# A change to a kernel

A Trainium2 kernel in Tile. Each change is traced through the code before it is run; then its result is given, and at the end why.

## The inputs

From the reference program:

~~~python
D_MODEL = 1024
BATCH = 1
SEQ = 128
DEPTH = 2
DEC_BATCH = 1
DEC_SEQ = 1024
PAST_LEN = 256
GRID_W = 64
N_EV = (DEPTH + 1) // 2
N_OD = DEPTH // 2
D_FF = 4 * D_MODEL
ALPHA = (2.0 * DEPTH) ** 0.25
BETA = (8.0 * DEPTH) ** -0.25
LN_EPS = 1e-5
RMS_EPS = 1e-6
Q_BLOCK = 128
ROPE_THETA = 10000.0
HY_DIM = D_MODEL // 2
HY_ORDER = 2
HY_SHORT = 3
HY_BANDS = 16
HY_EMB = 2 * HY_BANDS + 1
HY_FILT_HID = 64
HY_DECAY_MIN = 3.0
HY_DECAY_MAX = 15.0
MLA_HEADS = 8
MLA_NOPE = 64
MLA_ROPE = 32
MLA_V = 64
MLA_Q_RANK = 256
MLA_KV_RANK = 128
CV_DIM = D_MODEL // 2
CV_WIDTH = 31
GQA_HEADS = 8
GQA_KV_HEADS = 2
GQA_HD = 64
EV_SPLITS = (3 * HY_DIM, 3 * HY_DIM + MLA_Q_RANK, 3 * HY_DIM + MLA_Q_RANK + MLA_KV_RANK)
EV_IN = EV_SPLITS[2] + MLA_ROPE
EV_OUT = HY_DIM + MLA_HEADS * MLA_V
OD_SPLITS = (2 * CV_DIM, 2 * CV_DIM + GQA_HEADS * GQA_HD, 2 * CV_DIM + (GQA_HEADS + GQA_KV_HEADS) * GQA_HD)
OD_IN = OD_SPLITS[2] + GQA_KV_HEADS * GQA_HD
~~~

The reference program's inputs, by name, type and shape:

~~~text
x_prompt: float32 [1, 128, 1024]
x_sample: float32 [1, 1024, 1024]
cache_mla_ckv: float32 [1, 1, 256, 128]
cache_mla_krope: float32 [1, 1, 256, 32]
cache_gqa_k: float32 [1, 1, 256, 2, 64]
cache_gqa_v: float32 [1, 1, 256, 2, 64]
c: float32 [1, 1024]
c_ctx: float32 [1024]
ev_w_in: float32 [1, 1024, 1952]
hy_conv_w: float32 [1, 3, 1536]
hy_conv_b: float32 [1, 1536]
hy_filt_w1: float32 [1, 33, 64]
hy_filt_b1: float32 [1, 64]
hy_filt_w2: float32 [1, 64, 64]
hy_filt_b2: float32 [1, 64]
hy_filt_w3: float32 [1, 64, 2048]
hy_sin_freq: float32 [1, 64]
hy_decay: float32 [1, 2048]
hy_skip: float32 [1, 2, 512]
mla_q_norm_g: float32 [1, 256]
mla_w_uq: float32 [1, 256, 768]
mla_kv_norm_g: float32 [1, 128]
mla_w_ukv: float32 [1, 128, 1024]
ev_w_out: float32 [1, 1024, 1024]
od_w_in: float32 [1, 1024, 1792]
cv_dw_w: float32 [1, 31, 512]
cv_dw_b: float32 [1, 512]
cv_ln_g: float32 [1, 512]
cv_ln_b: float32 [1, 512]
gqa_q_norm_g: float32 [1, 64]
gqa_k_norm_g: float32 [1, 64]
od_w_out: float32 [1, 1024, 1024]
ada_w: float32 [2, 1024, 6144]
ada_b: float32 [2, 6144]
ln_g: float32 [2, 2, 1024]
ln_b: float32 [2, 2, 1024]
mlp_w1: float32 [2, 1024, 4096]
mlp_b1: float32 [2, 4096]
mlp_w2: float32 [2, 4096, 1024]
mlp_b2: float32 [2, 1024]
~~~

## The kernel

This version passes the check below. Parts that the changes do not touch are left out, as marked.

~~~python
import math
from collections import deque
from itertools import chain
import numpy as np
import concourse.bass as bass
import concourse.tile as tile
from concourse import mybir
from concourse.masks import make_identity
F32 = mybir.dt.float32
F32R = mybir.dt.float32r
AF = mybir.ActivationFunctionType
ALU = mybir.AluOpType
AX = mybir.AxisListType
D = 1024
NS = 1024
NP = 128
NT = NS + NP
# ... lines 18 to 20 left out
CW = 31
# ... lines 22 to 26 left out
GQA_SCALE = 64.0 ** -0.5
CHUNKS = ((0, 384), (384, 384), (768, 256))
KEYS = PAST + NS
# ... lines 30 to 43 stand in the diff
def _round_r(x):
    b = np.ascontiguousarray(x, np.float32).view(np.uint32).astype(np.uint64)
    b = (b + 0x7FF + ((b >> 12) & 1)) & 0xFFFFF000
    return b.astype(np.uint32).view(np.float32)
def _hl(x64):
    h = _round_r(x64.astype(np.float32))
    low = _round_r((x64 - h.astype(np.float64)).astype(np.float32))
    return h, low
# ... lines 52 to 60 left out
def constants():
# ... lines 62 to 71 left out
    for cs, fn in enumerate((np.cos, np.sin)):
        for r in range(2):
            for i in range(12):
                k = reps[r] if i < 8 else partners[r]
                ti = tl[i] if i < 8 else tl[i - 4]
                m = fn(np.pi * (2 * k[None, :] + 1) * ti[:, None] / 2048.0)
                fd[cs, r, :, i, 0], fd[cs, r, :, i, 1] = _hl(m)
# ... lines 79 to 88 stand in the diff
        for ab, sgn in enumerate((1.0, -1.0)):
            for par in range(2):
                for j in range(2):
                    tt = 2 * (128 * j + p) + par
# ... lines 93 to 97 left out
        h, low = _hl(row)
        zr[0, q], zr[1, q], zr[2, q] = h, h, low
        def ca(tt, sgn):
# ... lines 101 to 112 stand in the diff
    pi = np.zeros((128, 2, 2, 128), np.float32)
    for cs, fn in enumerate((np.cos, np.sin)):
        pd[:, cs, 0], pd[:, cs, 1] = _hl(fn(th))
        pi[:, cs, 0], pi[:, cs, 1] = _hl(fn(th.T) / 128.0)
    c["pdft"] = pd
    c["pinv"] = pi
    def rope(r):
        n = np.arange(NS)
        inv = 10000.0 ** (-np.arange(0, r, 2, dtype=np.float64) / r)
# ... lines 122 to 137 left out
    cond = np.stack([f["c"][0], f["c_ctx"]], 0)
# ... lines 139 to 182 left out
OUTS = {
    "y": (NT, D),
    "o_ckv": (NP, 128),
    "o_kr": (NP, 32),
# ... lines 187 to 292 stand in the diff
    def free(self):
        for b in self.bufs:
            b.free()
class Ring:
    def __init__(self, bufs, n):
        self.bufs, self.i = bufs, -1
        self.views = [(b, n * j) for b in bufs for j in range(b.n // n)]
    def get(self):
        self.i = (self.i + 1) % len(self.views)
        return self.views[self.i]
    def free(self):
        for b in self.bufs:
            b.free()
class Banks:
    def __init__(self, ap):
        self.ap, self.clock = ap, 0
        self.time = [0] * 8
    def get(self, k=1, among=range(8)):
        best = None
        for i in range(0, 9 - k):
            ts = self.time[i : i + k]
            if None in ts or i not in among or i + k - 1 not in among:
                continue
            if best is None or max(ts) < best[0]:
                best = (max(ts), i)
        if best is None:
            raise RuntimeError("no banks")
        for i in range(best[1], best[1] + k):
            self.time[i] = None
        return Bank(self, best[1], k)
    def put(self, b):
        for i in range(b.i, b.i + b.k):
            self.clock += 1
            self.time[i] = self.clock
class Bank:
    def __init__(self, banks, i, k):
        self.banks, self.i, self.k = banks, i, k
    def __call__(self, n=512, j=0, o=0, p=slice(None)):
        return self.banks.ap[p, self.i + j, o : o + n]
    def wide(self, n):
        return self.banks.ap[:, self.i : self.i + self.k].rearrange("p a b -> p (a b)")[:, :n]
    def view(self, n):
        return self.banks.ap[:, self.i : self.i + self.k, :n]
# ... lines 336 to 347 stand in the diff
        nc.vector.memset(self.ones, 1.0)
        self.small = cp.tile([128, 256], F32, name="small")
        self.small_i = 0
# ... lines 351 to 359 stand in the diff
        self.tt(low.r(n)[p], src, h.r(n)[p], ALU.subtract, eng=eng)
        return h, low
# ... lines 362 to 367 left out
    def ld(self, out, in_):
        self.nc.sync.dma_start(out=out, in_=in_)
    def load(self, ap, n, top=False):
        b = self.fa(n, top)
        out = b.f(n)
        if len(ap.shape) == 3:
            out = out.rearrange("p (a b) -> p a b", a=ap.shape[1])
        self.ld(out, ap)
        return b
    def load_split(self, ap, n):
        raw = self.load(ap, n)
        out = self.split(raw.f(n), n)
        raw.free()
        return out
    def misc(self, n, name):
        return self.cp.tile([128, n], F32, name=name)
    def mm(self, out, lhsT, rhs, start, stop):
        self.nc.tensor.matmul(out, lhsT, rhs, start=start, stop=stop)
    def mm3(self, out, lh, ll, rh, rl, start, stop):
        self.mm(out, lh, rh, start, False)
        self.mm(out, lh, rl, False, False)
        self.mm(out, ll, rh, False, stop)
    def tr(self, out, in_):
        self.nc.tensor.transpose(out, in_, self.ident)
    def tt(self, out, a, b, op, eng=None):
        (eng or self.nc.vector).tensor_tensor(out=out, in0=a, in1=b, op=op)
    def ts(self, out, a, s1, op0, s2=None, op1=None, eng=None):
        kw = {} if op1 is None else dict(op1=op1)
        (eng or self.nc.vector).tensor_scalar(out=out, in0=a, scalar1=s1, scalar2=s2, op0=op0, **kw)
    def stt(self, out, a, s, b, op0, op1):
        self.nc.vector.scalar_tensor_tensor(out=out, in0=a, scalar=s, in1=b, op0=op0, op1=op1)
    def act(self, out, in_, func, **kw):
        self.nc.scalar.activation(out=out, in_=in_, func=func, **kw)
    def cpy(self, out, in_):
        self.nc.scalar.copy(out=out, in_=in_)
# ... lines 403 to 405 left out
        self.ts(e, mean, eps, ALU.add, eng=g)
        self.tt(out, e, self.nhalf[:, :n], ALU.pow, eng=g)
    def spare(self, n=None):
        while self.later and n != 0:
            if next(self.later[0], self) is self:
                self.later.popleft()
            elif n is not None:
                n -= 1
    def ada_setup(self):
        nc, A = self.nc, self.A
# ... lines 416 to 418 left out
        self.act(e, c, AF.Exp, scale=-1.0)
# ... lines 420 to 427 left out
        nc, A = self.nc, self.A
# ... lines 429 to 433 left out
        bank = self.bk.get()
        for hf in range(2):
# ... lines 436 to 450 left out
        src = b2().rearrange("p (b i r) -> p i b r", b=4, i=4)[:, :, :, 0:2]
# ... lines 452 to 458 left out
        for _ in self.ada_steps(l, g):
            pass
    def mcol(self, l, q, f, cond):
        return self.modT[l][:, 2 * q + f // 4, f % 4, cond : cond + 1]
# ... lines 463 to 469 left out
    def bcast(self, ap, n):
        b = self.fa(n)
        self.ld(b.f(n), ap.to_broadcast([128, n]))
# ... lines 473 to 495 stand in the diff
            self.tr(bank(128, o=128 * j), xs[j])
        if f % 4 == 0:
            H.bufs.append(self.ra(3072))
        hh, hl = (H.bufs[-1].r(384, 768 * (f % 4) + 384 * i) for i in range(2))
        t = self.fa(384)
        for cond, (a, b) in enumerate(((0, 384),) if c < 2 else ((0, 256), (256, 384))):
            sc, sh = self.mcol(l, 3 * s + 1, f, cond), self.mcol(l, 3 * s, f, cond)
# ... lines 503 to 508 left out
    def h_chunk(self, l, s, c, xt):
        H = Chunk()
# ... lines 511 to 524 left out
        wh, wl = self.load_split(wap, 1024)
# ... lines 526 to 534 left out
        nc, A = self.nc, self.A
# ... lines 536 to 538 left out
        w2 = self.load_rows(A["fw2"], 128)
        cols = self.misc(3, "fcol")
        self.ld(cols, A["fcol"])
        src, wt, kk = z, w1, 33
# ... lines 543 to 573 left out
        nc, A = self.nc, self.A
# ... lines 575 to 590 left out
        ab = {}
# ... lines 592 to 676 left out
    def inproj_hyena(self, H):
        nc, A = self.nc, self.A
# ... lines 679 to 682 left out
        for t in range(12):
# ... lines 684 to 701 left out
            if t < 4:
                nc.gpsimd.memset(y.f(2, 1025), 0.0)
                self.Z.append(y)
# ... lines 705 to 712 stand in the diff
        for j in range(9):
            bank = self.bk.get()
            for k in range(8):
                hh, hl = (v[:, 128 * (j % 3) : 128 * (j % 3) + 128] for v in H[k][j // 3])
                self.mm3(bank(w), hh, hl, W[k][0].r(w), W[k][1].r(w), k == 0, k == 7)
            evac(j, bank)
# ... lines 719 to 747 stand in the diff
            pts = []
            for ct in ct2:
                z = self.Z[ct]
# ... lines 751 to 772 left out
            s3 = self.ra(256)
            nc.vector.tensor_copy(out=s3.r(256)[0:3], in_=b(256)[0:3])
            b.free()
            for x in pts:
# ... lines 777 to 784 stand in the diff
                self.ld(sp.f().rearrange("p (a b) -> p a b", a=4), self.spec[n][q, :, :, 256 * hf : 256 * hf + 256])
                bs = []
                for ab in range(2):
                    src = ab if ke else 1 - ab
                    b = self.bk.get()
                    for par in range(2):
# ... lines 791 to 802 stand in the diff
                    self.cpy(ob.f(256, 256 * i), bs[i](256, o=256))
                for i in range(2):
                    self.tt(abx.f(256, 256 * i), bs[i](256), ob.f(256, 256 * i), ALU.add)
                    self.tt(abp.f(256, 256 * i), bs[i](256), ob.f(256, 256 * i), ALU.subtract)
# ... lines 807 to 876 stand in the diff
            for b, nm in ((pd, "pdft"), (pi, "pinv")):
                g.dma_start(out=b.r(), in_=A[nm].rearrange("p c s k -> p (c s k)"))
            b = self.bk.get()
            for ct in range(4):
# ... lines 881 to 883 left out
            cs = []
# ... lines 885 to 891 left out
            hr, hi = sp.f(512), sp.f(512, 512)
# ... lines 893 to 915 left out
            for ct in range(4):
                self.tr(b(128, o=128 * ct), yt.f(128, 128 * ct))
            yt.free()
            for ct in range(4):
                self.hy_gate(n, ct, 1027, 128, b(128, o=128 * ct), skip)
# ... lines 921 to 941 stand in the diff
            self.ld(self.yd[0][ct][:, 0:1024], z.f(1024, 1))
            self.ld(self.yd[0][ct][:, 1024:1152], z.f(128, 1027))
            z.free()
    def hy_gate(self, n, ct, o, w, y, skip):
        x = self.load(self.xd[4 * n + ct][:, o : o + w], w)
        t = self.fa(w)
        z = self.Z[ct].f(w, o)
        self.stt(t.f(w), z, skip[:, 4 * n + ct : 4 * n + ct + 1], y, ALU.mult, ALU.add)
# ... lines 950 to 1016 stand in the diff
            g.memset(h.f(KEYS_ALL)[96:97], 1.0)
        pads = [self.fa(96) for _ in range(2)]
        for p in pads:
            g.memset(p.f(96)[:, 0:64], 0.0)
        def put_ck(bank, n, o):
            self.cpy(ck[0].r(n, o), bank(n))
            self.tt(ck[1].r(n, o), bank(n), ck[0].r(n, o), ALU.subtract)
            bank.free()
        def put_kr(bank, n, o):
            for i, (h, low) in enumerate(self.K):
                hs, ls = h.r(n, o)[64:96], low.r(n, o)[64:96]
                self.cpy(hs, bank(n)[64:96])
                self.tt(ls, bank(n)[64:96], hs, ALU.subtract)
            bank.free()
        b, b2 = self.bk.get(), self.bk.get()
        for j in range(2):
            self.tr(b(128, o=128 * j), cckv.f(128, 128 * j))
            nc.vector.tensor_copy(out=pads[j].f(32, 64), in_=ckr.f(32, 32 * j))
            self.tr(b2(128, o=128 * j)[0:96], pads[j].f(96))
        put_ck(b, 256, 0)
        put_kr(b2, 256, 0)
# ... lines 1038 to 1056 stand in the diff
            b = self.bk.get(1, MISCB)
            self.mm3(b(n), wh.r(128, 128 * pr), wl.r(128, 128 * pr), ck[0].r(n, o), ck[1].r(n, o), True, True)
            for i in range(2):
                h, low = self.K[2 * (pr % 2) + i]
                src = b(n)[64 * i : 64 * i + 64]
# ... lines 1062 to 1064 left out
    def mla_values(self, gr, ck, wkv):
        wh, wl = wkv
# ... lines 1067 to 1081 left out
        for _ in range(2):
# ... lines 1083 to 1195 left out
        for _ in prep(units[0], qs):
# ... lines 1197 to 1274 left out
        for pair in self.K:
# ... lines 1276 to 1290 left out
        self.tt(x.f(), x.f(), lg.f(), ALU.mult, eng=nc.gpsimd)
        self.tt(x.f(), x.f(), lb.f(), ALU.add, eng=nc.gpsimd)
        return x
    def out_proj(self, l, xsrc):
        nc, A = self.nc, self.A
        W = [self.load_split(A["w_out"][l, k], 1024) for k in range(8)]
# ... lines 1297 to 1328 left out
        for h, low in W:
# ... lines 1330 to 1334 left out
    def stream(self, raws, parts, eng=None):
        def get(ap, a=1):
            b, o = raws.get()
            raw = b.f(1024, o)
            self.ld(raw.rearrange("p (a n) -> p a n", a=a) if a > 1 else raw, ap)
            h, low = (b.r(1024, o) for b, o in (parts.get(), parts.get()))
            self.cpy(h, raw)
            self.tt(low, raw, h, ALU.subtract, eng=eng)
            return h, low
        return get
    def mlp(self, l, h2, dst, work):
        nc, A = self.nc, self.A
        b1 = self.misc(32, f"b1_{l}")
# ... lines 1348 to 1361 left out
        parts = Ring([self.ra(3072) for _ in range(3)], 1024)
        weights = self.stream(raws, parts)
        nxt = h2
# ... lines 1365 to 1370 stand in the diff
                for k in range(8):
                    self.mm3(bank(384), wh[:, 128 * k : 128 * k + 128], wl[:, 128 * k : 128 * k + 128], *h2[k], k == 0, k == 7)
                if ff % 4 == 0:
                    hid.append(self.ra(3072))
# ... lines 1375 to 1385 left out
            nxt = Chunk()
# ... lines 1387 to 1389 left out
            for s in range(2):
# ... lines 1391 to 1393 left out
                for fp in range(16):
                    wh, wl = weights(A["w2"][l, 2 * fp : 2 * fp + 2, :, 512 * s : 512 * s + 512].rearrange("a p n -> p a n"), 2)
# ... lines 1396 to 1404 left out
                        work(c, 1 + s, ff)
# ... lines 1406 to 1411 stand in the diff
                    t = self.fa(512)
                    self.tt(t.f(), banks[jj](), gate.f(512, 512 * s), ALU.mult)
                    banks[jj].free()
# ... lines 1415 to 1423 left out
            for b in (lg, lb, gs, gp):
                if b is not None:
                    b.free()
# ... lines 1427 to 1432 stand in the diff
        half = self.misc(4 * (CW + 3), "dwhalf")
# ... lines 1434 to 1440 left out
    def inproj_conv(self, H, chunks, lo, hi, rate, last, ahead=()):
        A = self.A
# ... lines 1443 to 1446 left out
        nxt = fetch(0)
        for i in range(4):
            buf, ws = self.conv_in[i], nxt
# ... lines 1450 to 1474 left out
        n, buf, out, o = hi - lo, self.conv_in[i], self.conv_out[i].f(hi - lo, lo), (CW + 3) * i
# ... lines 1476 to 1532 left out
        out, per = Chunk(), 3072 // (2 * n)
# ... lines 1534 to 1544 left out
        nc, A = self.nc, self.A
        g = nc.gpsimd
        rope = self.load(A["ropeg"].rearrange("p s j d -> p (s j d)"), 1024)
# ... lines 1548 to 1618 left out
        def tile(i, j, h, w):
            n = 256 if i else 512
            bank = self.bk.get()
            for k in range(8):
                hh, hl = (v[:, 128 * (j % 3) : 128 * (j % 3) + 128] for v in h[k])
                self.mm3(bank(n), hh, hl, *w[k], k == 0, k == 7)
            evac(i, j, bank)
# ... lines 1626 to 1647 left out
    def gqa(self, QT, K, V):
# ... lines 1649 to 1671 left out
        def kviews(pr, i):
            k1, k2 = K[pr // 2]
            full = lambda o, n: k1.r(n, o)
# ... lines 1675 to 1682 left out
        for pair in K:
            for b in pair:
                b.free()
    def run(self):
        nc, A = self.nc, self.A
        self.yd = [self.dram.tile([8, 128, NT], F32, name=f"yd{l}") for l in range(2)]
        self.ada_setup()
        self.ada_group(0, 0)
# ... lines 1691 to 1697 stand in the diff
        rope = self.load(A["ropem"].rearrange("p s j d -> p (s j d)"), 512)
        def evac(j, bank):
            sq, uu = self.fa(256), self.fa(480)
# ... lines 1701 to 1721 left out
            self.ld(UU[j], uu.f(480))
            uu.free()
# ... lines 1724 to 1738 stand in the diff
        x2 = self.x2 = self.dram.tile([NT, D], F32, name="x2")
        H1 = [Chunk() for _ in range(3)]
# ... lines 1741 to 1745 left out
        def work(c, part, i):
            if c and part == 0:
                next(ada, None)
            if c == 2 and part == 2 and i >= 8:
                next(aside, None)
# ... lines 1751 to 1760 stand in the diff
            tile(1, j, H1[j // 3], wkv)
            self.spare(CONV_RATE[2])
        wkv.free()
# ... lines 1764 to 1770 left out
        def rest():
            for j in range(6, 9):
                tile(0, j, H1[2], wq)
                yield
            done()
            wq.free()
# ... lines 1777 to 1782 stand in the diff
        self.conv_ln()
        self.mark("conv norm")
# ... lines 1785 to 1801 stand in the diff
        tc.tile_pool(name="psum", bufs=1, space=bass.MemoryType.PSUM) as pp,
# ... lines 1803 to 1809 stand in the diff
        return k
# ... lines 1811 to 1816 left out
    A = {k: nc.dram_tensor(k, v.shape, mybir.dt.from_np(v.dtype), kind="ExternalInput").ap() for k, v in arrays.items()}
    for k, s in OUTS.items():
        A[k] = nc.dram_tensor(k, s, F32, kind="ExternalOutput").ap()
# ... lines 1820 to 1831 left out
~~~

## The check

Each version is built for the chip and then run in the instruction-level simulator with its race detector on. The run must end, and the outputs must be finite and agree with the reference within bounds. A version can fail by a data race, a semaphore race, a deadlock, NaN or inf, wrong values, a read of memory that it has not written, or a refusal by the build. The simulator fills memory that was never written with NaN and refuses most reads of bytes that still belong to an earlier tile. Tile gives a tile its slot at its first write; tiles of one tag take their slots in the order in which the code first writes them, while other ready work may be reordered; a deadlock over slots is found when the kernel is built.

## Change 1, to the kernel above

~~~diff
--- before.py
+++ after.py
@@ -30,14 +30,13 @@
 KEYS_ALL = KEYS + NP
 BLOCK = 3072
 BLOCKS = 16
-CELL = 16
-SETTINGS = (((300, 1.0), (2000, 1.0), 0.5, 0.3, 5.0), ((100, 0.5), (2000, 1.0), 0.5, 0.5, 5.0))
+SLACK = 60
+KEEP = 4
 POOL_TAPS = 9
 LAG = 2
-ZT = 4
-WEAVE = "iiffff"
-ADA_RATE = 2, 4, 4, 4
+ADA_RATE = 2
 GSUB = 1
+MOST = 6, 5
 CONV_RATE = 16, 16, 8, 8
 MAXB, STB, PVB, MISCB = (0, 1), (2, 3, 4), (5, 6), (7,)
 UW = 1156
@@ -79,10 +78,9 @@
     c["fdft"] = fd
     p = np.arange(128)
     zf = np.zeros((4, 128, 2, 2, 2, 2, 128), np.float32)
-    zi = np.zeros((4, 128, 4, 2, 256), np.float32)
-    zm = np.zeros((128, 4, 2, 2), np.float32)
+    zi = np.zeros((4, 128, 2, 1026), np.float32)
     zr = np.zeros((3, 4, 128), np.float32)
-    te = 2 * np.arange(257)
+    te = 2 * np.arange(258)
     to = 2 * np.arange(256) + 1
     for q in range(4):
         k = kt[q]
@@ -101,12 +99,10 @@
             a = np.pi * (2 * k[:, None] + 1) * tt[None, :] / 2048.0
             return (np.cos(a) + sgn * np.sin(a)) / 2048.0
         sp = 1.0 if q < 2 else -1.0
-        for gi, m in enumerate((ca(te, sp), ca(te[:256], -sp), ca(to, sp), ca(to, -sp))):
-            zi[gi, :, q, 0], zi[gi, :, q, 1] = _hl(m[:, :256])
-        zm[:, q, 0, 0], zm[:, q, 1, 0] = _hl(ca(te, sp)[:, 256])
+        full = np.concatenate([ca(te, sp), ca(to, sp), ca(to, -sp), ca(te[:256], -sp)], 1)
+        zi[q, :, 0], zi[q, :, 1] = _hl(full)
     c["zfwd"] = zf
     c["zinv"] = zi
-    c["zmid"] = zm
     c["zrow"] = zr
     th = np.pi * (2 * p[None, :] + 1) * p[:, None] / 256.0
     pd = np.zeros((128, 2, 2, 128), np.float32)
@@ -187,106 +183,106 @@
     "o_k": (NP, 128),
     "o_v": (NP, 128),
 }
-class Void:
-    shape = ()
-    count = 0
-    def __getattr__(self, name):
-        return self
-    def __getitem__(self, key):
-        return self
-    def __call__(self, *args, **kw):
-        Void.count += 1
-        return self
-    def __iter__(self):
-        return iter((self, self))
 class Buf:
-    def __init__(self, arena, k, off, n, ap):
-        self.arena, self.k, self.off, self.n, self.ap = arena, k, off, n, ap
+    def __init__(self, arena, block, off, n, ap):
+        self.arena, self.block, self.off, self.n, self.ap = arena, block, off, n, ap
     def f(self, n=None, o=0):
         n = self.n - o if n is None else n
-        return self.ap[:, self.off + o : self.off + o + n]
+        return self.ap[:, o : o + n]
     def r(self, n=None, o=0):
         return self.f(n, o).bitcast(F32R)
     def free(self):
         self.arena.release(self)
-class Recorder:
-    def __init__(self):
-        self.log = []
-    def alloc(self, n, kind):
-        self.log.append([-(-n // CELL) * CELL, kind, Void.count, 1 << 30])
-        return Buf(self, len(self.log) - 1, 0, n, Void())
+class Arena:
+    def __init__(self, pool):
+        self.pool, self.clock = pool, 0
+        self.kind = [None] * BLOCKS
+        self.tile = [None] * BLOCKS
+        self.holes = [[(0, BLOCK, 0)] for _ in range(BLOCKS)]
+        self.used = self.peak = 0
+        self.most = {"f": BLOCKS, "r": BLOCKS}
+    def _empty(self, b):
+        return sum(h[1] - h[0] for h in self.holes[b]) == BLOCK
+    def _window(self, hs, n, top):
+        best, k = None, 0
+        while k < len(hs):
+            e = k
+            while e + 1 < len(hs) and hs[e + 1][0] == hs[e][1]:
+                e += 1
+            length = hs[e][1] - hs[k][0]
+            if length >= n:
+                if top:
+                    cand = ((0, length, max(h[2] for h in hs[k : e + 1])), hs[e][1] - n)
+                    if best is None or cand < best:
+                        best = cand
+                else:
+                    for i in range(k, e + 1):
+                        tot, age = 0, 0
+                        for j in range(i, e + 1):
+                            tot += hs[j][1] - hs[j][0]
+                            age = max(age, hs[j][2])
+                            if tot >= n:
+                                old = age <= self.clock - SLACK
+                                score = (0, length, age) if old else (1, age, length)
+                                if best is None or score < best[0]:
+                                    best = (score, hs[i][0])
+                                break
+            k = e + 1
+        return best
+    def alloc(self, n, kind, top=False):
+        n = -(-n // 16) * 16
+        best = None
+        in_use = sum(self.kind[b] == kind and not self._empty(b) for b in range(BLOCKS))
+        for b in range(BLOCKS):
+            if self.kind[b] == kind and (in_use < self.most[kind] or not self._empty(b)):
+                w = self._window(self.holes[b], n, top)
+                if w and (best is None or w[0] < best[0]):
+                    best = (w[0], b, w[1])
+        if in_use < self.most[kind] and (best is None or best[0][0] == 1 and sum(x != kind for x in self.kind) > KEEP):
+            for b in range(BLOCKS):
+                if self.kind[b] != kind and self._empty(b):
+                    age = max(h[2] for h in self.holes[b])
+                    if best is None or (1, age, 0) < best[0]:
+                        best = ((1, age, 0), b, BLOCK - n if top else 0)
+        if best is None:
+            raise RuntimeError(f"arena full: {n} of {kind}: {self.kind} {[sum(h[1] - h[0] for h in x) for x in self.holes]}")
+        _, b, off = best
+        if self.kind[b] != kind:
+            self.kind[b] = kind
+            self.holes[b] = [(0, BLOCK, max(h[2] for h in self.holes[b]))]
+        out = []
+        for x, y, t in self.holes[b]:
+            if y <= off or x >= off + n:
+                out.append((x, y, t))
+                continue
+            if x < off:
+                out.append((x, off, t))
+            if y > off + n:
+                out.append((off + n, y, t))
+        self.holes[b] = out
+        self.used += n
+        self.peak = max(self.peak, self.used)
+        return Buf(self, b, off, n, self.place(BLOCK * b + off, n))
+    def place(self, off, n):
+        if not hasattr(self, "ring"):
+            self.ring, self.at, self.k = self.pool.ring(4 * BLOCK * BLOCKS), 0, 0
+        def take(n):
+            self.k += 1
+            self.at += n
+            return self.ring.tile([128, n], F32, name=f"b{self.k}")
+        if off < self.at:
+            if self.at < BLOCK * BLOCKS:
+                take(BLOCK * BLOCKS - self.at)
+            self.at = 0
+        if off > self.at:
+            take(off - self.at)
+        return take(n)
     def release(self, buf):
-        self.log[buf.k][3] = Void.count
-def plan(log, reuse, extend, fresh, fit, mix):
-    cells = BLOCK // CELL
-    kinds = {"f": 1, "r": 2}
-    freed = np.full((BLOCKS, cells), -(1 << 30), np.int64)
-    death = np.zeros((BLOCKS, cells), np.int64)
-    typed = np.zeros((BLOCKS, cells), np.int8)
-    out = []
-    for n, kind, birth, end in log:
-        w, kd = n // CELL, kinds[kind]
-        live = death > birth
-        other = (typed == 3 - kd).any(1)
-        best = None
-        for b in range(BLOCKS):
-            lv = live[b]
-            empty = not lv.any()
-            bad = lv | (typed[b] == 3 - kd)
-            anew = False
-            if empty and bad.any():
-                options = [(bad, False), (np.zeros(cells, bool), True)]
-            else:
-                options = [(bad, False)]
-            for bd, anew in options:
-                c = np.concatenate([[0], np.cumsum(bd)])
-                ok = np.flatnonzero(c[w:] - c[:-w] == 0)
-                if not len(ok):
-                    continue
-                edge = [x for x in ok if x == 0 or bd[x - 1] or x + w == cells or bd[x + w]]
-                for x in edge:
-                    last = freed[b].max() if anew else freed[b, x : x + w].max()
-                    cost = reuse[1] * max(0.0, 1.0 - (birth - last) / reuse[0])
-                    if empty:
-                        cost += fresh + (0.1 if anew else 0.0)
-                    else:
-                        far = death[b][lv].max()
-                        cost += extend[1] * min(1.0, max(0, end - far) / extend[0])
-                    lo = x
-                    while lo > 0 and not bd[lo - 1]:
-                        lo -= 1
-                    hi = x + w
-                    while hi < cells and not bd[hi]:
-                        hi += 1
-                    cost += fit * (hi - lo - w) / cells
-                    if not anew and other[b]:
-                        cost += mix
-                    if best is None or cost < best[0]:
-                        best = (cost, b, x, anew)
-        if best is None:
-            plan.failed = len(out), live, typed
-            return None
-        _, b, x, anew = best
-        if anew:
-            typed[b] = 0
-            freed[b] = freed[b].max()
-        typed[b, x : x + w] = kd
-        death[b, x : x + w] = end
-        freed[b, x : x + w] = end
-        out.append((b, x * CELL, anew))
-    return out
-class Arena:
-    def __init__(self, pool, places):
-        self.pool, self.places, self.k = pool, places, 0
-        self.tile = [None] * BLOCKS
-    def alloc(self, n, kind):
-        b, off, anew = self.places[self.k]
-        self.k += 1
-        if anew or self.tile[b] is None:
-            self.tile[b] = self.pool.tile([128, BLOCK], F32, name=f"blk{b}_{self.k}", tag=f"blk{b}")
-        return Buf(self, self.k - 1, off, n, self.tile[b])
-    def release(self, buf):
-        pass
+        self.clock += 1
+        h = self.holes[buf.block]
+        h.append((buf.off, buf.off + buf.n, self.clock))
+        h.sort()
+        self.used -= buf.n
 class Chunk(list):
     def __init__(self):
         self.bufs = []
@@ -336,12 +332,12 @@
     def free(self):
         self.banks.put(self)
 class Kern:
-    def __init__(self, nc, A, cp, arena, P, dram):
-        self.nc, self.A = nc, A
-        self.cp, self.ar, self.bk, self.dram = cp, arena, Banks(P), dram
+    def __init__(self, tc, A, cp, pool, P, dram):
+        self.tc, self.nc, self.A = tc, tc.nc, A
+        self.cp, self.ar, self.bk, self.dram = cp, Arena(pool), Banks(P), dram
+        nc = self.nc
         self.ident = cp.tile([128, 128], F32, name="ident")
-        if not isinstance(nc, Void):
-            make_identity(nc, self.ident)
+        make_identity(nc, self.ident)
         self.nhalf = cp.tile([128, 16], F32, name="nhalf")
         nc.vector.memset(self.nhalf, -0.5)
         self.ones = cp.tile([128, 64], F32, name="ones")
@@ -351,9 +347,9 @@
         self.later = deque()
         self.mark = lambda name: None
     def fa(self, n, top=False):
-        return self.ar.alloc(n, "f")
+        return self.ar.alloc(n, "f", top)
     def ra(self, n, top=False):
-        return self.ar.alloc(n, "r")
+        return self.ar.alloc(n, "r", top)
     def split(self, src, n, p=slice(None), eng=None, top=False):
         h, low = self.ra(n, top), self.ra(n, top)
         self.cpy(h.r(n)[p], src)
@@ -473,23 +469,18 @@
         return b
     def h_first(self):
         A = self.A
-        H, bufs = [], [self.ra(3072, True) for _ in range(6)]
+        H = []
         for f in range(8):
             x = self.load(A["xT"][128 * f : 128 * f + 128], NT)
-            at = [[divmod(6 * f + 3 * s + c, 8) for c in range(3)] for s in range(2)]
-            view = lambda s, c, n=384: bufs[at[s][c][0]].r(n, 384 * at[s][c][1])
-            for c in range(3):
-                for cond, (a, b) in enumerate(((0, 384),) if c < 2 else ((0, 256), (256, 384))):
-                    sc, sh = self.mcol(0, 1, f, cond), self.mcol(0, 0, f, cond)
-                    self.act(view(0, c)[:, a:b], x.f(384, 384 * c)[:, a:b], AF.Identity, scale=sc, bias=sh)
+            hh, hl = self.ra(NT, True), self.ra(NT, True)
             for cond, (a, b) in enumerate(((0, NS), (NS, NT))):
                 sc, sh = self.mcol(0, 1, f, cond), self.mcol(0, 0, f, cond)
+                self.act(hh.r()[:, a:b], x.f()[:, a:b], AF.Identity, scale=sc, bias=sh)
                 self.ts(x.f()[:, a:b], x.f()[:, a:b], sc, ALU.mult, sh, ALU.add)
-            for c in range(3):
-                self.tt(view(1, c), x.f(384, 384 * c), view(0, c), ALU.subtract, eng=self.nc.gpsimd if f % 2 else None)
+            self.tt(hl.r(NT), x.f(NT), hh.r(NT), ALU.subtract, eng=self.nc.gpsimd if f % 2 else None)
             x.free()
-            H.append([(view(0, c), view(1, c)) for c in range(3)])
-        return H, bufs
+            H.append((hh, hl))
+        return H
     def h_tile(self, l, s, c, xs, H, f):
         bank = self.bk.get()
         for j in range(3):
@@ -705,8 +696,6 @@
             else:
                 self.ld(self.xd[t - 4][:, 1:1155], y.f(1154, 1))
                 y.free()
-            if t == ZT:
-                self.hyena_tables()
             self.mark(f"in-proj hyena {t}")
     def inproj_tok(self, wap, w, H, evac):
         W = [self.load_split(wap[:, k], w) for k in range(8)]
@@ -719,29 +708,21 @@
         for h, low in W:
             h.free()
             low.free()
-    def hyena_tables(self):
-        A, g = self.A, self.nc.gpsimd
-        zrow = self.misc(512, "zrow").bitcast(F32R)
-        g.dma_start(out=zrow[0:3], in_=A["zrow"].rearrange("r q k -> r (q k)"))
-        zf = []
-        for q in range(4):
-            for ab in range(2):
-                b = self.ra(1024, True)
-                g.dma_start(out=b.r(), in_=A["zfwd"][q, :, ab].rearrange("p r j s k -> p (r j s k)"))
-                zf.append(b)
-        self.hy_tables = zrow, zf
     def hyena(self):
         nc, A = self.nc, self.A
         g = nc.gpsimd
         skip = self.misc(8, "skip")
         self.ld(skip.rearrange("p (o t) -> p o t", t=4), A["skip"])
-        zrow, zf = self.hy_tables
-        zmid = self.misc(16, "zmid").bitcast(F32R)
-        g.dma_start(out=zmid, in_=A["zmid"].rearrange("p q s n -> p (q s n)"))
-        zi = []
-        for gi in range(4):
+        zrow = self.ra(512)
+        g.dma_start(out=zrow.r()[0:3], in_=A["zrow"].rearrange("r q k -> r (q k)"))
+        zf, zi = [], []
+        for q in range(4):
             b = self.ra(2048, True)
-            g.dma_start(out=b.r(), in_=A["zinv"][gi].rearrange("p q s n -> p (q s n)"))
+            g.dma_start(out=b.r(), in_=A["zfwd"][q].rearrange("p a r j s k -> p (a r j s k)"))
+            zf.append(b)
+        for q in range(4):
+            b = self.ra(2052, True)
+            g.dma_start(out=b.r(2052), in_=A["zinv"][q].rearrange("p s n -> p (s n)"))
             zi.append(b)
         def forward_in(ct2):
             pm = {}
@@ -777,8 +758,9 @@
                 for y in x:
                     y.free()
             return pm, s3
-        def forward(n, hf, UV):
+        def conv(n, hf):
             pm, s3 = forward_in((2 * hf, 2 * hf + 1))
+            UV = []
             for q in range(4):
                 ke = q < 2
                 sp = self.fa(1024)
@@ -791,12 +773,12 @@
                         out = b(256, o=256 * par)
                         extra = src == 0 and par == 0
                         for j in range(2):
-                            o, zq = (par * 2 + j) * 256, zf[2 * q + ab]
+                            o = ((ab * 2 + par) * 2 + j) * 256
                             h, low = pm[src, par]
-                            self.mm3(out, zq.r(128, o), zq.r(128, o + 128), h.r(256, 256 * j), low.r(256, 256 * j),
+                            self.mm3(out, zf[q].r(128, o), zf[q].r(128, o + 128), h.r(256, 256 * j), low.r(256, 256 * j),
                                      j == 0, j == 1 and not extra)
                         if extra:
-                            self.mm(out, zrow[0:3, 128 * q : 128 * q + 128], s3.r(256)[0:3], False, True)
+                            self.mm(out, zrow.r(128, 128 * q)[0:3], s3.r(256)[0:3], False, True)
                     bs.append(b)
                 ob, abx, abp = self.fa(512), self.fa(512), self.fa(512)
                 for i in range(2):
@@ -807,70 +789,58 @@
                     bs[i].free()
                 w2 = lambda ap: ap.rearrange("p (a b) -> p a b", a=2)
                 hb = lambda i: sp.f(256, 256 * i).unsqueeze(1).to_broadcast([128, 2, 256])
-                p1, p2, r1, r2 = ob, self.fa(512), self.fa(512), abp
-                self.tt(w2(r1.f()), w2(abp.f()), hb(1), ALU.mult, eng=g)
-                self.tt(w2(r2.f()), w2(abp.f()), hb(3), ALU.mult, eng=g)
+                p1, p2, r1 = ob, self.fa(512), self.fa(512)
                 self.tt(w2(p1.f()), w2(abx.f()), hb(0), ALU.mult)
                 self.tt(w2(p2.f()), w2(abx.f()), hb(2), ALU.mult)
-                self.tt(p1.f(256), p1.f(256), p2.f(256, 256), ALU.subtract)
-                self.tt(p1.f(256, 256), p1.f(256, 256), p2.f(256), ALU.add)
-                self.tt(r1.f(256), r1.f(256), r2.f(256, 256), ALU.add)
-                self.tt(r1.f(256, 256), r1.f(256, 256), r2.f(256), ALU.subtract)
+                self.tt(w2(r1.f()), w2(abp.f()), hb(1), ALU.mult, eng=g)
+                self.tt(w2(abp.f()), w2(abp.f()), hb(3), ALU.mult, eng=g)
+                r2 = abp
+                y, yx = abx, self.fa(512)
+                self.tt(y.f(256), p1.f(256), p2.f(256, 256), ALU.subtract)
+                self.tt(y.f(256, 256), p1.f(256, 256), p2.f(256), ALU.add)
+                self.tt(yx.f(256), r1.f(256), r2.f(256, 256), ALU.add)
+                self.tt(yx.f(256, 256), r1.f(256, 256), r2.f(256), ALU.subtract)
                 res = []
-                for op, t, eng in ((ALU.add, abx, g), (ALU.subtract, p2, None)):
-                    self.tt(t.f(), p1.f(), r1.f(), op, eng=eng)
+                for op, t, eng in ((ALU.add, p1, g), (ALU.subtract, p2, None)):
+                    self.tt(t.f(), y.f(), yx.f(), op, eng=eng)
                     res.append(self.split(t.f(512), 512, eng=eng))
                 UV.append(res)
-                self.spare(ADA_RATE[2 * n + hf])
-                for b in (sp, p1, p2, abx, abp, r1):
+                self.spare(ADA_RATE)
+                for b in (sp, p1, p2, abx, abp, r1, yx):
                     b.free()
-                if q < 3:
-                    yield
             for h, low in pm.values():
                 h.free()
                 low.free()
             s3.free()
-            yield
-        def inverse(n, hf, UV):
-            groups = ((0, 0, 1), (0, 1, 0), (1, 0, 1), (1, 1, 0))
             for i in range(2):
+                ct = 2 * hf + i
+                bs = [self.bk.get() for _ in range(3)]
+                groups = ((0, 0, 258, 0, 0, 0, 1), (1, 0, 256, 258, 1, 0, 1), (1, 256, 256, 514, 1, 1, 0), (2, 0, 256, 770, 0, 1, 0))
+                for bi, bo, wd, zo, pmn, ve, vo in groups:
+                    for q in range(4):
+                        h, low = UV[q][pmn]
+                        lo = 256 * (ve if q < 2 else vo) + 128 * i
+                        self.mm3(bs[bi](wd, o=bo), h.r(128, lo), low.r(128, lo), zi[q].r(wd, zo), zi[q].r(wd, 1026 + zo),
+                                 q == 0, q == 3)
+                mt = self.fa(512)
+                self.cpy(mt.f(256), bs[2](256))
+                self.cpy(mt.f(256, 256), bs[1](256, o=256))
                 y = self.fa(1024)
                 yv = y.f(1024)
-                for par in range(2):
-                    bs = []
-                    for gi in (2 * par, 2 * par + 1):
-                        pmn, ve, vo = groups[gi]
-                        tabs = [(zi[gi].r(), 256)] + [(zmid, 2)] * (gi == 0)
-                        for tab, wd in tabs:
-                            b = self.bk.get()
-                            for q in range(4):
-                                h, low = UV[q][pmn]
-                                lo, o = 256 * (ve if q < 2 else vo) + 128 * i, 2 * wd * q
-                                self.mm3(b(wd), h.r(128, lo), low.r(128, lo), tab[:, o : o + wd], tab[:, o + wd : o + 2 * wd],
-                                         q == 0, q == 3)
-                            if wd == 2:
-                                nc.vector.tensor_copy(out=yv[:, 512:513], in_=b(1))
-                                b.free()
-                            else:
-                                bs.append(b)
-                    mt, (b0, b1) = self.fa(256), bs
-                    self.cpy(mt.f(256), b1(256))
-                    b1.free()
-                    self.tt(yv[:, par:512:2], b0(256), mt.f(256), ALU.add)
-                    if par == 0:
-                        self.tt(yv[:, 1022:512:-2], b0(255, o=1), mt.f(255, 1), ALU.subtract)
-                    else:
-                        self.tt(yv[:, 1023:512:-2], b0(256), mt.f(256), ALU.subtract)
-                    b0.free()
-                    mt.free()
-                if i:
-                    for res in UV:
-                        for h, low in res:
-                            h.free()
-                            low.free()
-                self.hy_gate(n, 2 * hf + i, 1, 1024, yv, skip)
+                self.tt(yv[:, 0:512:2], bs[0](256), mt.f(256), ALU.add)
+                self.tt(yv[:, 1:512:2], bs[1](256), mt.f(256, 256), ALU.add)
+                self.tt(yv[:, 1022:512:-2], bs[0](255, o=1), mt.f(255, 1), ALU.subtract)
+                self.tt(yv[:, 1023:512:-2], bs[1](256), mt.f(256, 256), ALU.subtract)
+                nc.vector.tensor_copy(out=yv[:, 512:513], in_=bs[0](1, o=256))
+                for b in bs:
+                    b.free()
+                mt.free()
+                self.hy_gate(n, ct, 1, 1024, yv, skip)
                 y.free()
-                yield
+            for res in UV:
+                for h, low in res:
+                    h.free()
+                    low.free()
         def conv_prompt(n):
             sp = self.load(self.pspec[n][:, :], 1024)
             pd, pi = self.ra(512), self.ra(512)
@@ -921,21 +891,12 @@
             b.free()
             for b in (sp, pd, pi):
                 b.free()
-        order = [(n, hf) for n in range(2) for hf in range(2)]
-        UV = []
-        for _ in forward(*order[0], UV):
-            pass
-        for k, (n, hf) in enumerate(order):
-            nxt = []
-            f = forward(*order[k + 1], nxt) if k < 3 else iter(())
-            inv = inverse(n, hf, UV)
-            for step in WEAVE:
-                next(f if step == "f" else inv, None)
-            UV = nxt
-            self.mark(f"hyena conv {n} {hf}")
-            if k % 2 == 0:
-                conv_prompt(n)
-        for b in (*zf, *zi):
+        for n in range(2):
+            for hf in range(2):
+                conv(n, hf)
+                self.mark(f"hyena conv {n} {hf}")
+            conv_prompt(n)
+        for b in (zrow, *zf, *zi):
             b.free()
         for ct in range(4):
             z = self.Z[ct]
@@ -950,67 +911,13 @@
         self.tt(z, t.f(w), x.f(w), ALU.mult, eng=self.nc.gpsimd if w > 512 else None)
         x.free()
         t.free()
-    def mla_queries(self, UU):
-        A = self.A
-        rope = self.load(A["ropem"].rearrange("p s j d -> p (s j d)"), 512)
-        self.Q = Q = self.dram.tile([9, 128, 768], F32, name="qd")
-        W = []
-        for k in range(2):
-            raw, w = self.load(A["w_uq"][:, k], 768), self.ra(1536)
-            self.cpy(w.r(768), raw.f(768))
-            self.tt(w.r(768, 768), raw.f(768), w.r(768), ALU.subtract, eng=self.nc.gpsimd)
-            raw.free()
-            W.append(w)
-        yield
-        for c in range(3):
-            uu = self.fa(768)
-            self.ld(uu.f(768).rearrange("p (j d) -> p j d", j=3), UU[3 * c : 3 * c + 3, :, 0:256].rearrange("j p d -> p j d"))
-            cq = []
-            for k in range(2):
-                b = self.bk.get()
-                for jj in range(3):
-                    self.tr(b(128, o=128 * jj), uu.f(128, 256 * jj + 128 * k))
-                cq.append(self.split(b(384), 384))
-                b.free()
-            uu.free()
-            yield
-            for jj in range(3):
-                j = 3 * c + jj
-                for gr in range(2):
-                    bank = self.bk.get()
-                    for k in range(2):
-                        h, low = (v.r(128, 128 * jj) for v in cq[k])
-                        self.mm3(bank(384), h, low, W[k].r(384, 384 * gr), W[k].r(384, 768 + 384 * gr), k == 0, k == 1)
-                    q = self.fa(384)
-                    self.cpy(q.f(384), bank(384))
-                    bank.free()
-                    if j < 8:
-                        t = self.fa(128)
-                        qv = q.f(384).rearrange("p (h d) -> p h d", h=4)
-                        for ax in range(2):
-                            src = qv[:, :, 64 + 16 * ax : 80 + 16 * ax].rearrange("p h (b c) -> p h b c", b=2)
-                            tv = t.f(64, 64 * ax).rearrange("p (h b c) -> p h b c", h=4, b=2)
-                            sn = rope.f(16, 256 + 32 * j + 16 * ax).rearrange("p (b c) -> p b c", b=2)
-                            self.tt(tv, src[:, :, ::-1], sn.unsqueeze(1).to_broadcast([128, 4, 2, 8]), ALU.mult)
-                        cs = rope.f(32, 32 * j).unsqueeze(1).to_broadcast([128, 4, 32])
-                        self.tt(qv[:, :, 64:96], qv[:, :, 64:96], cs, ALU.mult)
-                        for ax in range(2):
-                            d = qv[:, :, 64 + 16 * ax : 80 + 16 * ax]
-                            self.tt(d, d, t.f(64, 64 * ax).rearrange("p (h d) -> p h d", h=4), ALU.add)
-                        t.free()
-                    self.ld(Q[j][:, 384 * gr : 384 * gr + 384], q.f(384))
-                    q.free()
-                    yield
-            for pair in cq:
-                for b in pair:
-                    b.free()
-        for b in (*W, rope):
-            b.free()
     def mla_prep(self, UU):
         nc, A = self.nc, self.A
         g = nc.gpsimd
+        rope = self.load(A["ropem"].rearrange("p s j d -> p (s j d)"), 512)
         cckv = self.load(A["c_ckv"], 256)
         ckr = self.load(A["c_kr"], 64)
+        cq = [None] * 6
         ck = [self.ra(KEYS_ALL, True), self.ra(KEYS_ALL, True)]
         self.K = [(self.ra(KEYS_ALL, True), self.ra(KEYS_ALL, True)) for _ in range(4)]
         for h, _ in self.K:
@@ -1038,19 +945,58 @@
         cckv.free()
         ckr.free()
         for c in range(3):
-            bs = [self.bk.get() for _ in range(2)]
+            bs = [self.bk.get() for _ in range(4)]
             for jj in range(3):
-                uu = self.load(UU[3 * c + jj][:, 256:480], 224)
-                self.tr(bs[0](128, o=128 * jj), uu.f(128))
-                self.tr(bs[1](128, o=128 * jj)[0:96], uu.f(96, 128))
+                uu = self.load(UU[3 * c + jj], 480)
+                for i in range(3):
+                    self.tr(bs[i](128, o=128 * jj), uu.f(128, 128 * i))
+                self.tr(bs[3](128, o=128 * jj)[0:96], uu.f(96, 384))
                 uu.free()
-            put_ck(bs[0], 384, 256 + 384 * c)
-            put_kr(bs[1], 384, 256 + 384 * c)
+            for i in range(2):
+                cq[3 * i + c] = self.split(bs[i](384), 384, top=True)
+                bs[i].free()
+            put_ck(bs[2], 384, 256 + 384 * c)
+            put_kr(bs[3], 384, 256 + 384 * c)
         for b in pads:
             b.free()
         self.mark("mla latents")
+        wh, wl = self.load_split(A["w_uq"].rearrange("p k n -> p (k n)"), 1536)
+        Q = self.dram.tile([9, 128, 768], F32, name="qd")
+        for gr in range(2):
+            for j in range(9):
+                c, jj = divmod(j, 3)
+                bank = self.bk.get()
+                for k in range(2):
+                    h, low = (v.r(128, 128 * jj) for v in cq[3 * k + c])
+                    o = 768 * k + 384 * gr
+                    self.mm3(bank(384), h, low, wh.r(384, o), wl.r(384, o), k == 0, k == 1)
+                q = self.fa(384)
+                self.cpy(q.f(384), bank(384))
+                bank.free()
+                if j < 8:
+                    t = self.fa(128)
+                    qv = q.f(384).rearrange("p (h d) -> p h d", h=4)
+                    for ax in range(2):
+                        src = qv[:, :, 64 + 16 * ax : 80 + 16 * ax].rearrange("p h (b c) -> p h b c", b=2)
+                        tv = t.f(64, 64 * ax).rearrange("p (h b c) -> p h b c", h=4, b=2)
+                        sn = rope.f(16, 256 + 32 * j + 16 * ax).rearrange("p (b c) -> p b c", b=2)
+                        self.tt(tv, src[:, :, ::-1], sn.unsqueeze(1).to_broadcast([128, 4, 2, 8]), ALU.mult)
+                    cs = rope.f(32, 32 * j).unsqueeze(1).to_broadcast([128, 4, 32])
+                    self.tt(qv[:, :, 64:96], qv[:, :, 64:96], cs, ALU.mult)
+                    for ax in range(2):
+                        d = qv[:, :, 64 + 16 * ax : 80 + 16 * ax]
+                        self.tt(d, d, t.f(64, 64 * ax).rearrange("p (h d) -> p h d", h=4), ALU.add)
+                    t.free()
+                self.ld(Q[j][:, 384 * gr : 384 * gr + 384], q.f(384))
+                q.free()
+        for pair in cq:
+            for b in pair:
+                b.free()
+        for b in (wh, wl, rope):
+            b.free()
+        self.mark("mla queries")
         wkv = self.load_split(A["w_ukv"], 1024)
-        return ck, wkv
+        return Q, ck, wkv
     def mla_keys(self, pr, ck, wkv):
         wh, wl = wkv
         for o, n in ((0, 512), (512, 512), (1024, 384)):
@@ -1365,6 +1311,7 @@
         for c in range(3):
             h2 = nxt
             hid = []
+            self.ar.most["f"] = 3
             for ff in range(32):
                 wh, wl = weights(A["w1"][l, ff].rearrange("p k m -> p (k m)"))
                 bank = self.bk.get()
@@ -1406,6 +1353,7 @@
                     if fp % 2 and s == 0:
                         next(ahead, None)
                     if s == 1 and fp == 12:
+                        self.ar.most["f"] = 8
                         lg, lb = (self.bcast(A[v][2 * l + 1 : 2 * l + 2], 1024) for v in ("ln_g", "ln_b"))
                 for jj in range(3):
                     gate = gp if 3 * c + jj == 8 else gs
@@ -1427,6 +1375,7 @@
             self.mark(f"mlp {l} down {c}")
         raws.free()
         parts.free()
+        self.ar.most["f"] = BLOCKS
     def conv_setup(self):
         dw = self.misc(4 * (CW + 3), "dw")
         self.ld(dw.rearrange("p (t j) -> p t j", t=4), self.A["dw"])
@@ -1691,7 +1640,8 @@
         self.mark("ada 0")
         self.filter_spectra()
         self.mark("filters")
-        Hv, bufs = self.h_first()
+        H = self.h_first()
+        Hv = [[(h.r(384, 384 * c), low.r(384, 384 * c)) for c in range(3)] for h, low in H]
         self.inproj_hyena(Hv)
         UU = self.dram.tile([9, 128, 480], F32, name="uu")
         qg, kg = self.bcast(A["qng"], 256), self.bcast(A["kvng"], 128)
@@ -1724,15 +1674,15 @@
         self.inproj_tok(A["w_ml"], 416, Hv, evac)
         for b in (qg, kg, rope):
             b.free()
-        for b in bufs:
-            b.free()
+        for h, low in H:
+            h.free()
+            low.free()
         self.mark("in-proj latent")
-        self.later.extend((self.ada_steps(0, 1), self.mla_queries(UU), self.ada_steps(0, 2)))
+        self.later.extend(self.ada_steps(0, g) for g in (1, 2))
         self.hyena()
         self.spare()
-        ck, wkv = self.mla_prep(UU)
-        self.mla(self.Q, ck, wkv)
-        self.spare()
+        Q, ck, wkv = self.mla_prep(UU)
+        self.mla(Q, ck, wkv)
         self.mark("mla")
         h2 = self.out_proj(0, A["x"])
         self.mark("out-proj 0")
@@ -1751,10 +1701,12 @@
         self.mlp(0, h2, x2, work)
         for _ in chain(ada, aside):
             pass
+        self.ar.most["f"] = MOST[0]
         self.conv_setup()
         self.inproj_conv(H1, (0, 1), 0, 753, CONV_RATE[0], False, self.h_steps(1, 0, 2, x2, H1[2]))
         self.inproj_conv(H1, (2,), 753, 1182, CONV_RATE[1], True)
         self.mark("in-proj conv")
+        self.ar.most["f"] = MOST[1]
         wkv = self.gqa_weights(512, 256)
         QT, KT, V, tile, done = self.gqa_prep()
         for j in range(9):
@@ -1777,6 +1729,7 @@
             H1[2].free()
         self.later.append(rest())
         self.mark("in-proj gqa")
+        self.ar.most["f"] = BLOCKS
         self.gqa(QT, K, V)
         self.spare()
         self.mark("gqa")
@@ -1785,17 +1738,7 @@
         h2 = self.out_proj(1, x2)
         self.mark("out-proj 1")
         self.mlp(1, h2, A["y"], lambda c, part, i: None)
-def places(A):
-    void, rec = Void(), Recorder()
-    Void.count = 0
-    Kern(void, A, void, rec, void, void).run()
-    for setting in SETTINGS:
-        out = plan(rec.log, *setting)
-        if out is not None:
-            return out
-    raise RuntimeError("no room")
 def build(tc, A, wrap=None):
-    at = places(A)
     with (
         tc.tile_pool(name="const", bufs=1) as cp,
         tc.tile_pool(name="arena", bufs=1) as ap,
@@ -1803,7 +1746,7 @@
         tc.tile_pool(name="dram", bufs=1, space=bass.MemoryType.DRAM) as dp,
     ):
         P = pp.tile([128, 8, 512], F32, name="P")
-        k = Kern(tc.nc, A, cp, Arena(ap, at), P, dp)
+        k = Kern(tc, A, cp, ap, P, dp)
         if wrap:
             wrap(k)
         k.run()
~~~

### Trace

**Step 1. The diff by hunk.**
- Constants: `CELL`, `SETTINGS`, `ZT`, `WEAVE` go; `SLACK`, `KEEP`, `MOST` come; `ADA_RATE` becomes 2.
- Tables: `zinv` becomes (4,128,2,1026), `zmid` goes, `te` has 258 entries.
- Allocator: `Void`, `Recorder`, `plan` and block tiles tagged `blk{b}` go. `Arena.alloc` chooses a block and offset during the trace; `place` obtains a separate tile per `Buf` from `self.pool.ring(4 * BLOCK * BLOCKS)`; `Buf.f` indexes from 0.
- `Kern` takes `tc` and builds its own `Arena(pool)`; `fa`/`ra` forward `top`.
- `h_first`: 16 buffers of 1152 instead of six of 3072.
- `hyena`: tables loaded inside it; `forward`/`inverse` merge into `conv`; three banks per inverse.
- MLA: queries return into `mla_prep`, four banks per chunk.
- `most["f"]` is set in `mlp` and `run`; `places(A)` goes.

**Step 2. Table widths and indices.** Is `full` 1026 wide? 258 + 256 + 256 + 256 = 1026. The load uses `ra(2052)`, rounded to 2064, and `b.r(2052)`; low parts start at 1026. Group offsets 0, 258, 514, 770 end at 258, 514, 770, 1026. `zf[q]` is 2·2·2·2·128 = 2048; the last `o` is ((1·2+1)·2+1)·256 = 1792, and its low half ends at 2048. All in range.

**Step 3. Inverse banks.** `bs[0]` holds columns 0..257, `bs[1]` holds 0..255 and 256..511, `bs[2]` holds 0..255. No matmul passes 512. The two groups in `bs[1]` run one after the other: q = 0..3 of the first end before the second's `q == 0` start. By the Trainium skill's PSUM page a start clears bits and not data, so the finished first sum survives. Sums and differences pair te with bank 2 and to with `bs[1](256, o=256)`, with the same `ve`,`vo` per table as the removed `groups`. Column 256 of `bs[0]` fills `yv[:, 512:513]`, replacing `zmid`. Written columns: even and odd 0..511, 512, then 1022 down to 514 (255 values) and 1023 down to 513 (256 values). The whole 1024 is covered.

**Step 4. Products in `conv`.** `p1` is `ob`, read by both adds and subtracts before being overwritten. `r1` reads `abp` before the in-place multiply by `hb(3)`, both on gpsimd and tracked. `y` overwrites `abx` only after `p1` and `p2` read it. `t = p1` is overwritten with y + yx after both halves of `y` were made. The algebra equals the removed one; `yx` is allocated and freed.

**Step 5. `h_first` and MLA.** `hh.r()[:, 0:1024]` and `[:, 1024:1152]` are written before `hl` is formed; `Hv` slices 384·c up to 1152. In `mla_prep` `UU[3c+jj]` is loaded at 480: transposes at 0, 128, 256 and 96 columns from 384 end at 480. `cq[3 * i + c]` is read as `cq[3 * k + c]`, all six filled. `Q` is returned and passed to `mla`. Bank demand of four, with MISC uses later, is within eight. `ada_steps(0, 1)` and `(0, 2)` are drained by `self.spare()` after hyena.

**Step 6. The ring's geometry.** 4·3072·16 = 196608 bytes, the same bytes as sixteen block tiles of 12288; no growth. Question: how does an arbitrary offset come out of a ring? `place` keeps `self.at` and, for a lower offset, runs `take(BLOCK * BLOCKS - self.at)`, sets `at = 0`, then `take(off - self.at)`, then the real `take(n)`. Every backward move is therefore one full lap, whose filler tiles cover all places between, whether or not live buffers stand there. Nothing writes or frees a filler.

**Step 7. Does a lap pass live buffers?** Trace `h_first`. For f = 0, `x` comes from an f block, `hh` and `hl` with `top=True` from r blocks, at the top end of a block. `top` places the second piece just below the first where the run allows it: in a fresh block `hh` is at block offset 3072 − 1152 = 1920 and `hl` at 768. That is already a step backward, so `hl` needs a wrap: filler from the end of `hh` to 49152, then filler from 0 to `hl`'s place. For f = 1 the remaining 768 is too small, so another block is used, and `hh`, `hl` again step backward. By f = 7 at least seven more laps have gone over `hh(0)`. Exact blocks depend on left-out code before, but the backward step inside one fresh block does not.

**Step 8. Does anything end `hh(0)` before those laps?** H is freed in `run` after `inproj_tok`: `for h, low in H: h.free()`. Its last readers are the latent matmuls, looping `for k in range(8)` over `H[k]`. So `hh(0)`'s last read follows the first matmul group, which needs H[7], and it lies many laps later in ring order.

**Step 9. Consequence.** A ring gives space in allocation order, and a later lap over a place stands behind the earlier tile there. `hh(1)` and everything up to `hl(7)` stand behind fillers that cover `hh(0)`. If the space is handed over in order, their slots wait for the release of `hh(0)`; that release waits for `inproj_tok`'s matmuls; those wait for the writes of `hh(7)` and `hl(7)`, which wait for their slots. The cycle closes. `Z`, `ck` and `self.K` repeat the pattern later. The removed code did not have this shape: one tile per block was sliced, and a lap over other blocks did not exist.

**Step 10. The counter-case.** Could fillers, never written, take no slot? Then offsets chosen by `alloc` no longer hold, and the ring packs real tiles in order; the total allocated before H dies, with per-tile `y` of 1156 and weights, exceeds 49152 columns quickly, so the ring again comes round to live `hh(0)`. The same cycle follows. Only a ring that ignores live earlier tiles under fillers and orders by real address overlap would escape. The Trainium skill does not say, and the printed lines do not show it.

**Step 11. Remaining places.** `most["f"]` limits bound blocks only; whether `alloc` raises "arena full" needs left-out allocations. `MOST[0]`, `MOST[1]` are 6 and 5, reset to `BLOCKS` before `gqa`. `make_identity(nc, ...)` is now unconditional and writes `ident` before use.

**Step 12. Weighing.** The arithmetic hunks close. The standing fault is `place`: full laps over live tiles in a first-in-first-out space, met when slots are assigned during the build, ahead of any simulated value. The expected outcome is a slot deadlock; a pass remains possible if the ring resolves overlaps by address only.

Verdict before the run: it deadlocks (chance of passing: 30 in 100).

### Result

The version passed the check.

## Why change 1 passed

A near version was refused by the build:

~~~text
ValueError: Not enough space for pool "arena" with 384 kb per partition, max_allocated=0 in MemoryType.SB. There was 198.03125 kb per partition left
  Pool allocated at kernel.py:1731
  line 1751, in kernel: build(tc, A)
  line 1730, in build: tc.tile_pool(name="const", bufs=1) as cp,
~~~

From that version to this one:

~~~diff
--- before.py
+++ after.py
@@ -30,6 +30,6 @@
 KEYS_ALL = KEYS + NP
 BLOCK = 3072
-BLOCKS = 32
-SLACK = 300
+BLOCKS = 16
+SLACK = 60
 KEEP = 4
 POOL_TAPS = 9
@@ -37,5 +37,5 @@
 ADA_RATE = 2
 GSUB = 1
-MOST = 99, 99
+MOST = 6, 5
 CONV_RATE = 16, 16, 8, 8
 MAXB, STB, PVB, MISCB = (0, 1), (2, 3, 4), (5, 6), (7,)
@@ -189,5 +189,5 @@
     def f(self, n=None, o=0):
         n = self.n - o if n is None else n
-        return self.ap[:, self.off + o : self.off + o + n]
+        return self.ap[:, o : o + n]
     def r(self, n=None, o=0):
         return self.f(n, o).bitcast(F32R)
@@ -250,5 +250,4 @@
         if self.kind[b] != kind:
             self.kind[b] = kind
-            self.tile[b] = self.pool.tile([128, BLOCK], F32, name=f"blk{b}_{self.clock}", tag=f"blk{b}")
             self.holes[b] = [(0, BLOCK, max(h[2] for h in self.holes[b]))]
         out = []
@@ -264,5 +263,19 @@
         self.used += n
         self.peak = max(self.peak, self.used)
-        return Buf(self, b, off, n, self.tile[b])
+        return Buf(self, b, off, n, self.place(BLOCK * b + off, n))
+    def place(self, off, n):
+        if not hasattr(self, "ring"):
+            self.ring, self.at, self.k = self.pool.ring(4 * BLOCK * BLOCKS), 0, 0
+        def take(n):
+            self.k += 1
+            self.at += n
+            return self.ring.tile([128, n], F32, name=f"b{self.k}")
+        if off < self.at:
+            if self.at < BLOCK * BLOCKS:
+                take(BLOCK * BLOCKS - self.at)
+            self.at = 0
+        if off > self.at:
+            take(off - self.at)
+        return take(n)
     def release(self, buf):
         self.clock += 1
@@ -1299,5 +1312,5 @@
             h2 = nxt
             hid = []
-            self.ar.most["f"] = 99
+            self.ar.most["f"] = 3
             for ff in range(32):
                 wh, wl = weights(A["w1"][l, ff].rearrange("p k m -> p (k m)"))
@@ -1341,5 +1354,5 @@
                         next(ahead, None)
                     if s == 1 and fp == 12:
-                        self.ar.most["f"] = 99
+                        self.ar.most["f"] = 8
                         lg, lb = (self.bcast(A[v][2 * l + 1 : 2 * l + 2], 1024) for v in ("ln_g", "ln_b"))
                 for jj in range(3):
~~~

The place that could break most easily is space. The near version had `BLOCKS = 32` and drew `self.pool.tile([128, BLOCK], F32, ...)` under one tag per block: 32 × 3072 × 4 = 393216 bytes, the message's 384 kb, against 198.03125 kb left. Here `BLOCKS = 16`, and the request is `self.pool.ring(4 * BLOCK * BLOCKS)`: 196608 bytes, or 192 KiB, about 6 KiB below that figure. The rule is the message's; the sum is the code's.

The second risk is the ring's reuse. `alloc` chooses addresses only from `self.holes`, and a hole returns only in `release`, so no real buffer is placed on a buffer still held. `place` reproduces that address: `take(BLOCK * BLOCKS - self.at)` and `take(off - self.at)` are fillers that advance `self.at`, and their tiles are discarded and never written. By the stated rule that a tile gets its slot at its first write, a filler likely claims nothing and waits for nothing. The pass shows that the laps cause no slot deadlock; the ring's own code is not printed, so the mechanism stays likely. The near run stopped at space and tests none of this.

The pass settles nothing about the chip.

The trace in hindsight. Step 9 went wrong: "a later lap over a place stands behind the earlier tile there." It assumed that the ring grants slots strictly in lap order and that an unwritten filler is an occupant. Step 6 had already noted "Nothing writes or frees a filler", and the check says a slot comes at the first write.

Step 10 then rejected the likely case by claiming that the offsets would "no longer hold". The printed `take` adds `n` to `self.at` for fillers and buffers alike, and `alloc` takes only holes, so a lap passes over `hh(0)` without any real tile needing its bytes.

Step 7's backward step inside one block is arithmetically right (1920, then 768) if the second piece lands in that block, but a backward step alone is no wait. Its seven further laps likewise rest on that placement.

Step 6's 196608 bytes is correct. Step 12 ranked an unprinted ring behaviour above the printed disjointness of addresses.

To carry over. When an allocator that picks explicit addresses is laid over a ring with filler tiles, add the ring's bytes against the pool limit, then check whether fillers are ever written and whether real tiles overlap while held, before inferring a deadlock from laps.
